# A change to a kernel

A Trainium2 kernel in Tile. Each change is traced through the code before it is run; then its result is given, and at the end why.

## The inputs

From the reference program:

~~~python
D_MODEL = 1024
BATCH = 1
SEQ = 512
DEPTH = 1
N_MIXERS = 2
EXPAND = 2
BRANCH = EXPAND * D_MODEL
EPS = 1e-6
DA_HEAD = 64
DA_HEADS = BRANCH // (2 * DA_HEAD)
DA_VDIM = 2 * DA_HEAD
Q_BLOCK = 128
S5_GROUP = 16
S5_GROUPS = BRANCH // S5_GROUP
S5_STATE = 64
S5_CHUNK = 128
DT_MIN = 1e-3
DT_MAX = 1e-1
POOL_WINDOWS = (2, 4, 8, 16)
POOL_GROUPS = len(POOL_WINDOWS)
POOL_GROUP_DIM = D_MODEL // 8
POOL_WIDTH = POOL_GROUPS * POOL_GROUP_DIM
DN_HEAD_DIM = 128
DN_HEADS = D_MODEL // 128
DN_WIDTH = DN_HEADS * DN_HEAD_DIM
CONV_WIDTH = 4
CHUNK = 64
FFN_HIDDEN = ((8 * D_MODEL // 3) + 127) // 128 * 128
N_SUBLAYERS = 3
RMS_EPS = 1e-6
L2_EPS = 1e-6
MIX_IN_SIZES = (POOL_WIDTH, DN_WIDTH, DN_WIDTH, DN_WIDTH, DN_WIDTH, DN_HEADS, DN_HEADS, D_MODEL, D_MODEL)
MIX_IN_WIDTH = int(sum(MIX_IN_SIZES))
MIX_IN_SPLITS = tuple(int(s) for s in np.cumsum(MIX_IN_SIZES)[:-1])
_drawn_inputs = setup_inputs
def setup_inputs(seed=0):
    out = dict(first_inputs(seed))
    for name, value in second_inputs(seed + 1).items():
        if name != "x":
            out[name + "_2"] = value
    return out
def setup_inputs(seed=0):
    import zlib
    import numpy as np
    out = dict(_drawn_inputs(seed))
    spreads = {}
    factors = {'l0_norm_g': 3.021,
     'l0_q_norm_g': 5.514,
     'l0_k_norm_g': 7.018,
     'l0_lam_q1': 200.0,
     'l0_lam_k2': 3.317,
     'l0_head_norm_g': 5.757,
     'ada_b_2': 7.054,
     'norm_g_2': 3.883,
     'a_log_2': 3.242,
     'dn_norm_g_2': 23.126,
     'pool_scale_2': 12.499}
    for name, (base, spread) in spreads.items():
        noise = np.random.default_rng([zlib.crc32(name.encode()), seed]).standard_normal(out[name].shape)
        drawn = base * np.exp(spread * noise) if base else spread * noise
        out[name] = __import__('jax').numpy.asarray(drawn.astype(out[name].dtype))
    for name, factor in factors.items():
        out[name] = (out[name] * factor).astype(out[name].dtype)
    return out
~~~

## The kernel

This version passes the check below. Parts that the changes do not touch are left out, as marked.

~~~python
import math
import heapq
from contextlib import ExitStack
import concourse.bass as bass
import concourse.tile as tile
from concourse import mybir
from concourse._compat import with_exitstack
F32 = mybir.dt.float32
F32R = mybir.dt.float32r
AF = mybir.ActivationFunctionType
ALU = mybir.AluOpType
AX = mybir.AxisListType
P = 128
S = 512
NT = S // P
D = 1024
KD = D // P
EPS = 1e-6
NEG = -3.0e38
DA_HEADS = 16
BRANCH = 2048
LAM0 = 0.8 - 0.6
SLOPES = [2.0 ** (-8.0 * (i + 1) / DA_HEADS) for i in range(DA_HEADS)]
FFN = 2816
KF = FFN // P
SLOTS = 61
PRIO = 300
DL = dict(ada=25.0, qk=10.0, p0=10.0, wt=6.0, o=14.0, U=10.0, hn=8.0, lev=3.5, ch=2.2, cs=20.0, po=8.0, pr=18.0, T=3.0, hi=0, pairs=1)
ORDER = ("M1", "M4", "M6", "M7", "M5", "M2", "M3")
AHEAD = {"M6": ("M2",)}
TOTAL = [80, 80, 80, 60]
EXTRA = [4, 0, 0, 0, 0, 0, 0, 0]
class Net:
    def __init__(self, ctx, tc, a):
        self.tc, self.nc, self.a = tc, tc.nc, a
        nc = self.nc
        pool = lambda name, bufs=1, **k: ctx.enter_context(tc.tile_pool(name=name, bufs=bufs, **k))
        self.const = pool("const")
        self.hp = pool("hp")
        self.wp = pool("wp", 4)
        self.wk = pool("wk", SLOTS)
        self.sp = pool("sp", 4)
        self.dram = pool("dram", 1, space=bass.MemoryType.DRAM)
        self.ps = pool("ps", 1, space=bass.MemoryType.PSUM)
        self.now, self.seq, self.tasks = 0.0, 0, []
        self.mod, self.ada_queue, self.ada_busy, self.scratch, self.early = {}, [], False, None, []
        self.ident = self.const.tile([P, P], F32, name="ident")
        self.mhalf = self.const.tile([P, 8], F32, name="mhalf")
        nc.vector.memset(self.mhalf, -0.5)
        self.x = [None] * NT
    def later(self, delay, fn):
        heapq.heappush(self.tasks, (self.now + delay, self.seq, fn))
        self.seq += 1
    def spend(self, us):
        self.now += us
        while self.tasks and self.tasks[0][0] <= self.now:
            self.run(heapq.heappop(self.tasks)[2])
    def run_until(self, cond):
        while not cond():
            due, _, fn = heapq.heappop(self.tasks)
            self.now = max(self.now, due)
            self.run(fn)
    def run(self, fn):
        if DL["hi"]:
            with self.tc.high_priority(offset=DL["hi"]):
                fn()
        else:
            fn()
    def mm(self, out, a, b, start=True, stop=True, onto=False):
        self.nc.tensor.matmul(out, a, b, start=start, stop=stop, skip_group_check=onto)
        n = math.prod(b.shape[1:])
        self.now += 0.00167 * n if b.dtype == F32 else max(0.107, 0.00042 * n)
    def mm3(self, out, a, b, first, last, onto=False):
        self.mm(out, a[0], b[0], first, False, onto)
        self.mm(out, a[0], b[1], False, False, onto)
        self.mm(out, a[1], b[0], False, last, onto)
    def transpose4(self, out, src):
        for j in range(4):
            self.nc.tensor.transpose(out[:, j * P:(j + 1) * P], src(j), self.ident)
            self.now += 0.11
    def bank(self, name):
        return self.ps.tile([P, 512], F32, tag="b", name=name, bufs=8)
    def tile(self, name, dt=F32):
        return self.wk.tile([P, 512], dt, tag="w", name=name)
    def split(self, hi, lo, src):
        return (self.nc.scalar.copy(hi, src),
                self.nc.vector.tensor_tensor(lo, src, hi.bitcast(F32), op=ALU.subtract))
    def raw_w(self, src, kk, nn):
        raw = self.wp.tile([P, kk, nn], F32, tag="raw", name="raw", bufs=3)
        self.nc.sync.dma_start(raw, src.rearrange("(k p) n -> p k n", p=P))
        return raw
    def load_w(self, src, kk, nn):
        if self.early:
            return self.early.pop(0)
        return self.split_w(self.raw_w(src, kk, nn))
    def split_w(self, raw, pin=False):
        _, kk, nn = raw.shape
        hi = self.wp.tile([P, kk, nn], F32R, tag="whi", name="whi")
        lo = self.wp.tile([P, kk, nn], F32R, tag="wlo", name="wlo")
        ins = self.split(hi, lo, raw)
        if pin:
            for i in ins:
                self.tc.keep_in_program_order(i)
        return hi, lo
    def bcast(self, dst, row, eng=None):
        (eng or self.nc.gpsimd).dma_start(dst, row.unsqueeze(0).broadcast_to([P, row.shape[0]]))
    def load_x(self, t):
        self.x[t] = [self.tile("x") for _ in range(2)]
        for i in range(2):
            self.nc.sync.dma_start(self.x[t][i], self.a["x"][0, t * P:(t + 1) * P, i * 512:i * 512 + 512])
    def gemm_tok(self, act, kt, w, evict, tail=0, before=None):
        banks = {}
        ng = kt // 2
        def part(g, wt, t):
            if t not in banks:
                banks[t] = self.bank("acc")
            for j in range(2):
                k = 2 * g + j
                self.mm3(banks[t], act(k, t), (wt[0][:, j, :], wt[1][:, j, :]), k == 0, k == kt - 1)
                self.spend(0)
            if g == ng - 1:
                evict(t, banks[t])
        load = lambda g: self.load_w(w[g * 256:(g + 1) * 256, :], 2, 512)
        if ng <= 4 and not tail and DL["pairs"]:
            wts = [load(g) for g in range(ng)]
            for t0 in (0, 2):
                for g in range(ng):
                    for t in (t0, t0 + 1):
                        part(g, wts[g], t)
            return
        for g in range(ng - tail):
            wt = load(g)
            for t in range(NT):
                part(g, wt, t)
        if tail:
            wts = [load(g) for g in range(ng - tail, ng)]
            for t in range(NT):
                if before:
                    before(t)
                for i, wt in enumerate(wts):
                    part(ng - tail + i, wt, t)
    def gemm_feat(self, w, evict):
        banks = [self.bank("acc") for _ in range(2)]
        for g in range(2):
            hi, lo = self.load_w(w[g * 512:(g + 1) * 512, :], 4, 256)
            for n in range(2):
                for j in range(4):
                    k = 4 * g + j
                    c = slice(n * P, (n + 1) * P)
                    self.mm3(banks[n], (hi[:, j, c], lo[:, j, c]), self.hmov(k), k == 0, k == KD - 1)
                    self.spend(0)
                if g == 1:
                    evict(n, banks[n])
    def gemm_col(self, w, kt, mov, evict):
        hi, lo = self.load_w(w, kt, P)
        b = self.bank("acc")
        for k in range(kt):
            self.mm3(b, (hi[:, k, :], lo[:, k, :]), mov(k), k == 0, k == kt - 1)
            self.spend(0)
        evict(b)
    def gemm_quad(self, sta, evicts):
        banks = [self.bank("acc") for _ in range(4)]
        for half in range(2):
            self.run_until(lambda: self.ready >= 2 * half + 2)
            c = slice(256 * half, 256 * half + 256)
            for n in range(4):
                for k in range(KD):
                    self.mm3(banks[n][:, c], sta[n](k), tuple(h[:, k, c] for h in self.hT), k == 0, k == KD - 1)
                    self.spend(0)
                if half:
                    evicts[n](banks[n])
    MOVING = dict(M1="B11", M2="B21", M3="B22", M4="T4", M5="T1", M6="T2", M7="T3")
    PLACE = dict(M1=(0, 0), M2=(0, 0), M6=(1, 0), M7=(1, 1), M4=(2, 0), M5=(2, 1), M3=(2, 1))
    def quarter(self, src):
        if self.half is None:
            self.half = [self.wp.tile([P, 8, P], F32R, tag=n, name=n) for n in ("whi", "wlo")]
            hi, lo = (x[:, 0:4] for x in self.half)
        else:
            hi, lo = (x[:, 4:8] for x in self.half)
            self.half = None
        self.split(hi, lo, src)
        return hi, lo
    def fast_load(self, w):
        nc = self.nc
        raw = [self.wp.tile([P, 4, 256], F32, tag="raw", name="raw", bufs=3) for _ in range(2)]
        for g in range(2):
            nc.sync.dma_start(raw[g], w[g * 512:(g + 1) * 512, :].rearrange("(k p) n -> p k n", p=P))
        a11, a21, a12, a22 = (raw[i][:, :, c:c + P] for i in range(2) for c in (0, P))
        S1, S2, S3, S4 = (self.tile(f"S{i + 1}").rearrange("p (k n) -> p k n", k=4) for i in range(4))
        sub = lambda o, x, y, op=ALU.subtract, e=nc.vector: e.tensor_tensor(o, x, y, op=op)
        sub(S3, a11, a21, e=nc.gpsimd)
        sub(S1, a21, a22, ALU.add, nc.gpsimd)
        sub(S2, S1, a11)
        sub(S4, a12, S2, e=nc.gpsimd)
        return dict(M1=a11, M2=a12, M3=S4, M4=a22, M5=S1, M6=S2, M7=S3)
    def fast_feat(self, jobs):
        nc = self.nc
        self.half = None
        st = []
        two = lambda x: x.rearrange("p (b n) -> p b n", b=2)
        twice = lambda x: x.unsqueeze(1).broadcast_to([P, 2, 256])
        def load(i):
            st.append(dict(w=self.fast_load(jobs[i][0]), banks={}, st={}))
        def mul(i, m):
            d, need = st[i], self.MOVING[m]
            b, half = self.PLACE[m]
            if b not in d["banks"]:
                d["banks"][b] = self.bank("acc")
            out = d["banks"][b][:, 256 * half:256 * half + 256]
            self.run_until(lambda: self.parts.get(need, 0) >= 2)
            for x in AHEAD.get(m, ()) + (m,):
                if x not in d["st"]:
                    d["st"][x] = self.quarter(d["w"][x])
            hi, lo = d["st"][m]
            onto = m in ("M2", "M3")
            for k in range(4):
                self.mm3(out, (hi[:, k, :], lo[:, k, :]), self.quads[need](k), k == 0 and not onto, k == 3, onto)
                self.spend(0)
        def ends(i, m):
            d, bk = st[i], st[i]["banks"]
            add = lambda o, x, y: nc.vector.tensor_tensor(o, x, y, op=ALU.add)
            if m == "M1":
                d["u"], d["d0"], d["d1"] = self.tile("u"), self.tile("d0"), self.tile("d1")
                nc.scalar.copy(d["u"][:, :256], bk[0][:, :256])
            elif m == "M6":
                add(d["u"][:, 256:], d["u"][:, :256], bk[1][:, :256])
            elif m == "M7":
                add(d["u"][:, :256], d["u"][:, 256:], bk[1][:, 256:])
            elif m == "M5":
                add(two(d["d1"]), twice(d["u"][:, :256]), two(bk[2]))
            elif m == "M3":
                add(d["d0"][:, 256:], d["u"][:, 256:], bk[2][:, 256:])
                jobs[i][1](bk[0][:, :256], d["d0"], d["d1"])
        for q in self.late:
            self.later(0.2, lambda q=q: q[3](*q[:3]))
        for i in range(len(jobs)):
            load(i)
            for m in ORDER:
                mul(i, m)
                ends(i, m)
    def hact(self, k, t):
        return tuple(h[:, k, t * P:(t + 1) * P] for h in self.hT)
    def hmov(self, k):
        return self.hT[0][:, k, :], self.hT[1][:, k, :]
    def rstd(self, ssq, n, count):
        nc = self.nc
        ms = self.sp.tile([P, 8], F32, tag="ms", name="ms")
        nc.vector.tensor_scalar(ms[:, :n], ssq, 1.0 / count, EPS, op0=ALU.mult, op1=ALU.add)
        r = self.sp.tile([P, 8], F32, tag="rs", name="rs")
        nc.gpsimd.tensor_tensor(r[:, :n], ms[:, :n], self.mhalf[:, :n], op=ALU.pow)
        return r[:, :n]
    def norm_start(self, gain, shift, quads=False):
        self.scratch = None
        self.hT = [self.hp.tile([P, KD, S], F32R, tag=f"hT{i}", name=f"hT{i}") for i in range(2)]
        self.gain, self.shift, self.ready = gain, shift, 0
        if not quads:
            return self.norm_tile
        self.parts, self.rows_, self.quads, self.extra, self.late = {}, {}, {}, {}, []
        self.inside = dict(B11=(0, 0), B21=(4, 0), B12=(0, 256), B22=(4, 256), T1=(0, 256))
        for q, (k0, c) in self.inside.items():
            self.quads[q] = lambda k, k0=k0, c=c: tuple(h[:, k0 + k, c:c + 256] for h in self.hT)
        for q in ("T3", "T2", "T4"):
            x = [[self.tile(q, F32R).rearrange("p (k n) -> p k n", k=2) for _ in range(2)] for _ in range(2)]
            self.extra[q] = x
            self.quads[q] = lambda k, x=x: tuple(h[k // 2][:, k % 2, :] for h in x)
        return self.quad_tile
    def norm_reset(self):
        self.ssq = [self.sp.tile([P, 2], F32, tag="ssq", name="ssq") for _ in range(NT)]
    def norm_half(self, t, half):
        self.nc.scalar.activation(self.tile("tmp"), self.x[t][half], AF.Square,
                                  accum_out=self.ssq[t][:, half:half + 1])
    def norm_rstd(self, t):
        s = self.ssq[t]
        self.nc.vector.tensor_tensor(s[:, 0:1], s[:, 0:1], s[:, 1:2], op=ALU.add)
        return self.rstd(s[:, 0:1], 1, D)
    def norm_rows(self, t, r, half):
        nc = self.nc
        h = self.tile("hn")
        nc.vector.scalar_tensor_tensor(h, self.x[t][half], r, self.gain[half], op0=ALU.mult, op1=ALU.mult)
        if self.shift is not None:
            (nc.gpsimd if half else nc.vector).tensor_tensor(h, h, self.shift[half], op=ALU.add)
        return h
    def norm_tile(self, t, delay=None):
        delay = DL["hn"] if delay is None else delay
        r = self.norm_rstd(t)
        for half in range(2):
            h = self.norm_rows(t, r, half)
            def go(half=half, h=h):
                b = self.bank("sc")
                self.transpose4(b, lambda j: h[:, j * P:(j + 1) * P])
                ks = slice(4 * half, 4 * half + 4)
                ts_ = slice(t * P, (t + 1) * P)
                with self.tc.high_priority(offset=PRIO):
                    self.split(self.hT[0][:, ks, ts_], self.hT[1][:, ks, ts_], b.rearrange("p (k n) -> p k n", k=4))
                self.ready += half
            self.later(delay + 1.3 * half, go)
    def quad_tile(self, t):
        nc = self.nc
        r = self.norm_rstd(t)
        h0, h1 = (self.norm_rows(t, r, half) for half in range(2))
        def go(q, h, t):
            b = self.bank("sc")
            self.transpose4(b, lambda j: h[:, j * P:(j + 1) * P])
            c = slice(t % 2 * P, t % 2 * P + P)
            b4 = b.rearrange("p (k n) -> p k n", k=4)
            with self.tc.high_priority(offset=PRIO):
                if q in ("T2", "T3", "T4"):
                    hi, lo = self.extra[q]
                    for i in range(2):
                        self.split(hi[i][:, :, c], lo[i][:, :, c], b4[:, 2 * i:2 * i + 2])
                else:
                    k0, c0 = self.inside[q]
                    cs = slice(c0 + c.start, c0 + c.stop)
                    self.split(self.hT[0][:, k0:k0 + 4, cs], self.hT[1][:, k0:k0 + 4, cs], b4)
            self.parts[q] = self.parts.get(q, 0) + 1
            self.ready += q in ("B21", "B22")
        if t < 2:
            self.rows_[t] = h0, h1
            parts = (("B11", h0), ("B21", h1))
        else:
            p0, p1 = self.rows_[t - 2]
            T = {q: self.tile(q) for q in ("T1", "T2", "T3", "T4")}
            sub = lambda o, x, y, e=nc.vector: e.tensor_tensor(T[o], x, y, op=ALU.subtract)
            sub("T3", h1, h0, nc.gpsimd)
            sub("T1", h0, p0)
            sub("T2", h1, T["T1"])
            sub("T4", p1, T["T2"])
            parts = [("B12", h0), ("B22", h1)] + [(q, T[q]) for q in ("T3", "T2", "T4")]
            self.late.append(("T1", T["T1"], t, go))
        for i, (q, h) in enumerate(parts):
            self.later(DL["hn"] + 1.3 * i + (DL["T"] if q[0] == "T" else 0), lambda q=q, h=h: go(q, h, t))
    def gated_add(self, gate, squares, then=None):
        nc = self.nc
        def evict(half, t, bank):
            if half and then:
                with self.tc.high_priority(offset=PRIO):
                    finish(half, t, bank)
                    then(t)
            else:
                finish(half, t, bank)
        def finish(half, t, bank):
            if gate is None:
                nc.vector.tensor_tensor(self.x[t][half], bank, self.x[t][half], op=ALU.add)
            else:
                tmp = self.tile("tmp")
                nc.vector.tensor_tensor(tmp, bank, gate[half], op=ALU.mult)
                nc.vector.tensor_tensor(self.x[t][half], self.x[t][half], tmp, op=ALU.add)
            if squares:
                self.norm_half(t, half)
        return evict
    def ada_init(self):
        nc = self.nc
        self.silu_c = self.const.tile([P, KD], F32, name="silu_c")
        e = self.sp.tile([P, KD], F32, tag="ms", name="ec")
        nc.scalar.activation(e, self.cols[:, 3:11], AF.Exp, scale=-1.0)
        nc.vector.tensor_scalar(e, e, 1.0, None, op0=ALU.add)
        nc.vector.reciprocal(e, e)
        nc.vector.tensor_tensor(self.silu_c, self.cols[:, 3:11], e, op=ALU.mult)
        self.ones = self.const.tile([P, P], F32R, name="ones")
        nc.vector.tensor_scalar(self.ones, self.ident, 0.0, 1.0, op0=ALU.mult, op1=ALU.add)
    def ada(self, s, kind, step, scratch=False):
        nc, a = self.nc, self.a
        dst = self.mod[s, kind] = [None, None]
        if scratch:
            if self.scratch is None:
                self.scratch = [self.hp.tile([P, KD, S], dt, tag=f"hT{i}", name=f"ada{i}") for i, dt in ((0, F32), (1, F32R))]
                self.turn = {}
            sc = self.scratch
        def tile_(name, dt=F32, places=None):
            if not scratch:
                return self.tile(name, dt)
            n = self.turn[name] = self.turn.get(name, -1) + 1
            return sc[0 if dt == F32 else 1][:, places[n % len(places)], :]
        def one(k, half, acc):
            c0 = s * 3 * D + kind * D + half * 512
# ... lines 376 to 385 left out
            ab = self.tile("ab")
            self.bcast(ab, a["ada_b_2"][0, c0:c0 + 512])
            gb = None
            if kind == 1:
                gb = tile_("gb", places=(4, 5))
                self.bcast(gb, a["norm_g_2"][0, s, half * 512:half * 512 + 512])
            hi, lo = tile_("ahi", F32R, (0, 1)), tile_("alo", F32R, (2, 3))
            self.split(hi, lo, acc)
            self.later(DL["ada"], lambda: go(half, hi, lo, ab, gb))
            if half == 0:
                self.later(step, lambda: one(0, 1, None))
            else:
                self.ada_busy = False
                self.later(step, self.ada_next)
        def go(half, hi, lo, ab, gb):
            b = self.bank("sc")
            self.mm(b, self.ones, hi, True, False)
            self.mm(b, self.ones, lo, False, True)
            nc.vector.tensor_tensor(ab, b, ab, op=ALU.add)
            if kind == 1:
                nc.vector.scalar_tensor_tensor(ab, ab, 1.0, gb, op0=ALU.add, op1=ALU.mult)
            if kind == 2 and s != 1:
                nc.vector.tensor_scalar(ab, ab, 0.5, None, op0=ALU.mult)
            dst[half] = ab
        self.ada_queue.append(lambda: one(0, 0, None))
        self.ada_next()
    def ada_next(self):
        if self.ada_queue and not self.ada_busy:
            self.ada_busy = True
            self.ada_queue.pop(0)()
    def ada_wait(self, *need):
        self.run_until(lambda: all(self.mod[n][1] is not None for n in need))
    def attention_layer(self):
        nc, a, sp = self.nc, self.a, self.sp
        small = lambda name, n=1: self.const.tile([P, n], F32, name=name)
# ... lines 421 to 423 left out
        for t in range(NT):
            self.load_x(t)
            if t < 3:
                raws.append(self.raw_w(w[t * 256:t * 256 + 256, 0:512], 2, 512))
            if t == 0:
                nc.sync.dma_start(self.ident, a["k_ident"])
                gain = [self.tile("gain") for _ in range(2)]
# ... lines 431 to 435 left out
            self.norm_tile(t, 2.6 * t)
            if t < len(raws):
                early.append(self.split_w(raws[t], True))
        self.early = early
        d3 = self.tile("d3")
# ... lines 441 to 456 left out
        q_, k_, v_, z_, o_, og_, av_ = {}, {}, {}, {}, {}, {}, {}
        done = dict(attn=-1, og=0)
        def qk(g, which, tail=0):
            dst = [[self.tile("qkT", F32R) for _ in range(4)] for _ in range(2)]
            los = [self.tile("qkl", F32R) for _ in range(4)]
# ... lines 462 to 464 left out
            def across(out, src):
                nc.sync.dma_start(out.bitcast(F32), src.bitcast(F32))
            def evict(t, bank):
                raw = self.tile("qraw")
                nc.scalar.copy(raw, bank)
                sq = self.tile("sq")
                nc.scalar.activation(sq, raw, AF.Square)
                ss = sp.tile([P, 8], F32, tag="ss8", name="ss8")
                nc.vector.tensor_reduce(ss, sq.rearrange("p (h d) -> p h d", d=64), axis=AX.X, op=ALU.add)
                r = self.rstd(ss, 8, 64)
                r3 = raw.rearrange("p (h d) -> p h d", d=64)
                nc.gpsimd.tensor_tensor(r3, r3, r.unsqueeze(2).broadcast_to([P, 8, 64]), op=ALU.mult)
                self.later(DL["qk"] + 1.5 * t, lambda: trans(t, raw))
            def trans(t, raw):
                b = self.bank("tr")
# ... lines 480 to 502 left out
        def vg(g):
            v_[g] = [self.tile("v") for _ in range(NT)]
            self.gemm_tok(self.hact, KD, w[:, 2 * BRANCH + g * 512:2 * BRANCH + g * 512 + 512],
                          lambda t, bank: nc.scalar.copy(v_[g][t], bank))
        def zg(g):
            z = [self.tile("z") for _ in range(4)]
            for i in range(2):
                c0 = 3 * BRANCH + g * 512 + i * 256
                self.gemm_feat(w[:, c0:c0 + 256], lambda n, bank: nc.scalar.copy(z[2 * i + n], bank))
            for t in z:
                nc.scalar.activation(t, t, AF.Silu)
            z_[g] = z
            for i in range(4):
                if 4 * g + i in o_:
                    self.later(2.0 + 1.5 * i, lambda h=4 * g + i: og(h))
        def attn(g, total):
            step = [total / 4 * f for f in (0.13, 0.20, 0.29, 0.38)]
            def head(h):
                bias = self.tile("bias")
                nc.scalar.mul(bias, d3, SLOPES[h])
                st = sp.tile([P, 2, NT], F32, tag="st", name="st")
                rs = sp.tile([P, 2, NT], F32, tag="rsum", name="rsum")
                unit(h, 0, bias, st, rs)
            def unit(h, b, bias, st, rs):
                L = P * (b + 1)
                (qs, _), (ks, kl) = q_[g], k_[g]
                hs = slice(h % 4 * P, h % 4 * P + P)
                W = max(L, 256)
                mx = sp.tile([P, 2], F32, tag="mx", name="mx")
                p_ = []
                for m in range(2):
# ... lines 534 to 537 left out
                    pt = self.tile(f"p{m}")
                    nc.vector.tensor_tensor_reduce(pt[:, :L], s[:, :L], bias[:, S - L:], scale=1.0, scalar=NEG,
                                                   op0=ALU.add, op1=ALU.max, accum_out=mx[:, m:m + 1])
                    p_.append(pt)
                nc.vector.tensor_scalar(mx, mx, -1.0, None, op0=ALU.mult)
                for m in range(2):
                    nc.scalar.activation(p_[m][:, :L], p_[m][:, :L], AF.Exp, bias=mx[:, m:m + 1],
                                         accum_out=st[:, m, b:b + 1])
                nc.vector.reciprocal(rs[:, :, b], st[:, :, b])
                co = sp.tile([P, 1], F32, tag="co", name="co")
                nc.vector.scalar_tensor_tensor(co, st[:, 0, b:b + 1], nlam, rs[:, 1, b:b + 1], op0=ALU.mult, op1=ALU.mult)
                nc.vector.scalar_tensor_tensor(p_[0][:, :L], p_[1][:, :L], co, p_[0][:, :L], op0=ALU.mult, op1=ALU.add)
                self.later(DL["p0"] + b, lambda: trans(h, b, p_[0], rs))
                if b < NT - 1:
                    self.later(step[b], lambda: unit(h, b + 1, bias, st, rs))
                elif h % 4 < 3:
                    self.later(step[b], lambda: head(h + 1))
            def trans(h, b, p0, rs):
                tr = self.bank("tr")
                for c in range(b + 1):
                    nc.tensor.transpose(tr[:, c * P:(c + 1) * P], p0[:, c * P:(c + 1) * P], self.ident)
                    self.now += 0.11
                wt = self.tile("wt")
                nc.scalar.copy(wt[:, :P * (b + 1)], tr[:, :P * (b + 1)])
                self.later(DL["wt"], lambda: weigh(h, b, wt, rs))
            def weigh(h, b, wt, rs):
                if b == 0:
                    av_[h] = self.bank("av")
                av = av_[h]
                for c in range(b + 1):
                    self.mm(av[:, b * P:(b + 1) * P], wt[:, c * P:(c + 1) * P], v_[g][c][:, h % 4 * P:(h % 4 + 1) * P], c == 0, c == b)
                if b < NT - 1:
                    return
                o = self.tile("o")
# ... lines 572 to 574 left out
                sq = self.tile("sq")
                nc.scalar.activation(sq, o, AF.Square)
                ss = sp.tile([P, NT], F32, tag="ss4", name="ss4")
# ... lines 578 to 581 left out
                if g in z_:
                    self.later(DL["o"], lambda: og(h))
                if h % 4 == 3:
                    done["attn"] = g
            head(4 * g)
        def og(h):
            tr = self.bank("tr")
            self.transpose4(tr, lambda b: o_[h][:, b * P:(b + 1) * P])
            f = self.tile("ogf")
            nc.vector.scalar_tensor_tensor(f, tr, hg, z_[h // 4][h % 4], op0=ALU.mult, op1=ALU.mult)
            og_[h] = (self.tile("oghi", F32R), self.tile("oglo", F32R))
            self.split(*og_[h], f)
            done["og"] += 1
        def wo(g, ng=1, then=None):
            act = lambda k, t: tuple(o[:, t * P:(t + 1) * P] for o in og_[4 * g + k])
            need = lambda t: self.run_until(lambda: done["og"] >= 4 * (g + ng))
            if ng == 1:
                need(0)
            for half in range(2):
                ev = self.gated_add(None, then, self.lazily(then) if half and then else None)
                cs = slice(half * 512, half * 512 + 512)
                self.gemm_tok(act, 4 * ng, a["l0_w_out"][g * 512:(g + ng) * 512, cs], lambda t, b: ev(half, t, b),
                              2 * ng if half and then else 2 * (ng - 1), need)
        def attn_done(g):
            self.run_until(lambda: done["attn"] >= g)
        qk(0, 0, 4)
        qk(0, 1)
        self.ada_init()
        vg(0)
        attn(0, TOTAL[0])
        zg(0)
        self.ada(0, 0, 6)
        qk(1, 0)
        qk(1, 1)
        vg(1)
        attn_done(0)
        attn(1, TOTAL[1])
        zg(1)
        self.ada(0, 1, 6)
        qk(2, 0)
        qk(2, 1)
        vg(2)
        attn_done(1)
# ... lines 625 to 627 left out
        wo(0)
        qk(3, 0)
        qk(3, 1)
        vg(3)
        attn_done(2)
        attn(3, TOTAL[3])
        self.ada(0, 2, 3)
        wo(1)
        zg(2)
# ... lines 637 to 639 left out
    def ffn(self, s, win, wout, nxt):
        nc = self.nc
        sg, gT, gs = {}, {}, {}
        def gate(i):
            def done(bank, d0, d1):
                for o, d in ((d0[:, :256], bank), (d1, d1), (d0[:, 256:], d0[:, 256:])):
                    nc.scalar.activation(o, d, AF.Silu)
                sg[i] = d0, d1
            return done
        def up(i):
            def done(bank, *d):
                c = slice(0, 256), slice(256, 512)
                nc.vector.tensor_tensor(d[0][:, c[0]], bank, sg[i][0][:, c[0]], op=ALU.mult)
                nc.gpsimd.tensor_tensor(d[1], d[1], sg[i][1], op=ALU.mult)
                nc.gpsimd.tensor_tensor(d[0][:, c[1]], d[0][:, c[1]], sg[i][0][:, c[1]], op=ALU.mult)
                for n in range(2):
                    gT[2 * i + n] = d[n]
            return done
        if s == 2:
            self.ada(2, 2, 3.0)
        wts = [self.load_w(win[g * 512:(g + 1) * 512, c0:c0 + 256], 4, 256) for c0 in (0, FFN) for g in range(2)]
        sta = lambda n: lambda k: tuple(x[:, k % 4, n % 2 * P:n % 2 * P + P] for x in wts[n // 2 * 2 + k // 4])
        first = [self.tile("d0") for _ in range(2)]
        sg[0] = first
        def ev_up(n, bank):
            gT[n] = sg[0][n]
            nc.vector.tensor_tensor(gT[n], bank, gT[n], op=ALU.mult)
# ... lines 667 to 671 left out
        def act(k, t):
            if k not in gs:
                gs[k] = self.tile("gs", F32R), self.tile("gs", F32R)
                self.split(*gs[k], gT[k])
            return tuple(g[:, t * P:(t + 1) * P] for g in gs[k])
        if s == 0:
            self.ada(1, 0, 2.5, True)
            self.ada(1, 1, 2.5, True)
        self.ada_wait((s, 2))
        self.norm_reset()
# ... lines 682 to 684 left out
    def lazily(self, make):
        fn = []
        def call(t):
            if not fn:
                fn.append(make())
            fn[0](t)
        return call
    def next_norm(self, s):
        self.ada_wait((s, 0), (s, 1))
        return self.norm_start(self.mod[s, 1], self.mod[s, 0], s != 1)
    def mixer(self):
        nc, a, sp = self.nc, self.a, self.sp
        H = 8
        win = a["mix_w_in_2"][0]
        C = self.const
        sl = lambda t: slice(t * P, (t + 1) * P)
        ch = lambda x: x.rearrange("p (t n) -> p t n", t=NT)
        bc4 = lambda x: x.unsqueeze(2).broadcast_to([P, NT, P])
        small = lambda name, n=NT: sp.tile([P, n], F32, tag=f"sm{n}", name=name, bufs=24 if n == NT else 4)
        cst = self.tile("cst")
# ... lines 705 to 711 left out
        Q_ = [self.tile(f"Q{i}") for i in range(3)]
        for q in Q_:
            nc.gpsimd.memset(q, 0.0)
        G = lambda name: C.tile([P, H, NT], F32, name=name)
        beta, gc, egc = G("beta"), G("gc"), G("egc")
        gdram = self.dram.tile([H, S], F32, name="gdram")
        fl = lambda x: x.rearrange("p h t -> p (h t)")
        st = {"gates": False, "qkv": -1, "delta": -1, "og": 0}
        def ev_ba(bank):
            ba = self.tile("ba")
            nc.scalar.copy(ba[:16], bank[:16, :])
            self.later(1.5, lambda: ba_trans(ba))
        def ba_trans(ba):
# ... lines 725 to 729 left out
            work = self.tile("gwork")
# ... lines 731 to 753 left out
            def cumsum():
                cs = self.bank("sc")
                self.mm(cs[:, :32], tri, fl(y))
                nc.vector.tensor_copy(fl(gc), cs[:, :32])
                nc.scalar.activation(egc, gc, AF.Exp)
                self.later(1.0, rows)
            def rows():
                tr2 = self.bank("sc")
                nc.tensor.transpose(tr2[:32, :P], fl(gc), self.ident)
                gt = self.tile("gt")
                nc.vector.tensor_copy(gt[:32, :P], tr2[:32, :P])
                nc.gpsimd.dma_start(gdram.rearrange("h (t n) -> (h t) n", n=P), gt[:32, :P])
                st["gates"] = True
            self.later(DL["cs"], cumsum)
        conv_out = {}
        def ev_conv(n):
            def ev(bank):
                r = self.tile("cvr")
                nc.scalar.copy(r, bank)
                y = self.tile("cvy")
                nc.scalar.activation(y, bank, AF.Copy, scale=cw[:, 3, n:n + 1])
                for j in (1, 2, 3):
                    nc.vector.scalar_tensor_tensor(y[:, j:], r[:, :S - j], cw[:, 3 - j, n:n + 1], y[:, j:],
                                                   op0=ALU.mult, op1=ALU.add)
                nc.scalar.activation(y, y, AF.Silu)
                conv_out[n] = y
            return ev
        def conv(n):
            self.gemm_col(win[:, 512 + n * P:512 + (n + 1) * P], KD, self.hmov, ev_conv(n))
        def mm4(out, a_, b_, t0=0, cols=lambda x: x):
            for t in range(t0, NT):
                self.mm(cols(out[:, sl(t)]), a_[:, sl(t)], cols(b_[:, sl(t)]))
        def delta(h):
            yq, yk, yv = conv_out[h], conv_out[8 + h], conv_out[16 + h]
            d = {}
            def decays():
                row = self.tile("row")
                self.bcast(row, gdram[h], nc.gpsimd)
                E, ET, er = self.tile("E"), self.tile("ET"), self.tile("er")
                nc.vector.tensor_tensor(ch(E), ch(row), bc4(gc[:, h, :]), op=ALU.subtract)
                ekd = small("ekd")
                nc.vector.tensor_tensor(ekd, ch(row)[:, :, P - 1], gc[:, h, :], op=ALU.subtract)
                nc.gpsimd.affine_select(ch(ET), ch(E), [[0, NT], [1, P]], ALU.is_ge, NEG, base=0, channel_multiplier=-1)
                nc.gpsimd.affine_select(ch(E), ch(E), [[0, NT], [-1, P]], ALU.is_gt, -NEG, base=0, channel_multiplier=1)
                egl = small("egl")
                d.update(E=E, ET=ET, qd=er, egl=egl, ekd=ekd)
                self.later(4.0, lambda: exps(row, E, ET, er, egl, ekd))
            def exps(row, E, ET, er, egl, ekd):
                nc.scalar.activation(er, row, AF.Exp)
                nc.scalar.activation(egl, ch(row)[:, :, P - 1], AF.Exp)
                nc.scalar.activation(ekd, ekd, AF.Exp)
                nc.scalar.activation(ET, ET, AF.Exp)
                nc.scalar.activation(E, E, AF.Exp, scale=-1.0)
                nc.vector.tensor_tensor(er, yq, er, op=ALU.mult)
            def products():
# ... lines 809 to 811 left out
                kt = self.tile("kt")
                nc.scalar.copy(kt, trk)
                sq = self.tile("sq")
                nc.scalar.activation(sq, trk, AF.Square)
                nc.vector.tensor_reduce(ssq[:, NT:], ch(sq), axis=AX.X, op=ALU.add)
                trq = self.bank("sc")
                self.transpose4(trq, lambda t: yq[:, sl(t)])
                sq = self.tile("sq")
                nc.scalar.activation(sq, trq, AF.Square)
                nc.vector.tensor_reduce(ssq[:, 0:NT], ch(sq), axis=AX.X, op=ALU.add)
                nc.vector.tensor_scalar(ssq, ssq, EPS, None, op0=ALU.add)
                r = small("rqk", 2 * NT)
# ... lines 824 to 833 left out
            def products2():
# ... lines 835 to 839 left out
                substitution()
                qk = self.bank("sc")
                mm4(qk, yk, yq)
                nc.vector.tensor_tensor(ET, qk, ET, op=ALU.mult)
                kd = self.tile("kd")
                nc.vector.tensor_tensor(ch(kd), ch(kt), bc4(d["ekd"]), op=ALU.mult)
                nc.vector.tensor_tensor(ch(kt), ch(kt), bc4(d["bB"]), op=ALU.mult)
                d["kd"] = kd
                self.later(2.0, values)
            def values():
                trv = self.bank("sc")
                self.transpose4(trv, lambda t: yv[:, sl(t)])
                vb = self.tile("vb")
                for t in range(NT):
                    nc.scalar.activation(vb[:, sl(t)], trv[:, sl(t)], AF.Copy, scale=d["bv"][:, t:t + 1])
                d["vb"] = vb
            def substitution():
                A = d["E"]
                tmp = self.tile("abd")
                nc.vector.tensor_tensor(ch(tmp), ch(A), bmask.unsqueeze(1).broadcast_to([P, NT, P]), op=ALU.mult)
                Ac = sp.tile([P, NT, 16], F32, tag="Ac", name="Ac", bufs=1)
                nc.vector.tensor_reduce(Ac, tmp.rearrange("p (t b j) -> p t j b", t=NT, b=8), axis=AX.X, op=ALU.add)
                La = [self.tile("La").rearrange("p (i t j) -> p i t j", i=8, t=NT) for _ in range(2)]
                xs = sp.tile([P, NT, 16], F32, tag="xs", name="xs", bufs=1)
                pr = sp.tile([P, NT, 16], F32, tag="pr", name="pr", bufs=1)
                nc.vector.tensor_copy(xs, delta0.unsqueeze(1).broadcast_to([P, NT, 16]))
                def shuffles(i0):
                    for i in range(max(i0, 1), i0 + 4):
                        nc.vector.stream_shuffle(La[i // 8][:, i % 8], Ac, [i] * 16 + [16 + i] * 16)
                    self.later(0.7, (lambda: shuffles(i0 + 4)) if i0 < 12 else (lambda: solve(0)))
                def solve(j0):
                    for j in range(j0, min(j0 + 3, 15)):
                        for i0, i1, L in ((j + 1, 8, La[0]), (max(j + 1, 8), 16, La[1])):
                            if i0 < i1:
                                o8 = i0 // 8 * 8
                                nc.vector.tensor_tensor(pr[:, :, i0:i1], L[:, i0 - o8:i1 - o8, :, j].rearrange("p i t -> p t i"),
                                                        xs[:, :, j:j + 1].broadcast_to([P, NT, i1 - i0]), op=ALU.mult)
                        nc.vector.tensor_tensor(xs[:, :, j + 1:], xs[:, :, j + 1:], pr[:, :, j + 1:], op=ALU.subtract)
                    self.later(0.7, (lambda: solve(j0 + 3)) if j0 < 12 else expand)
                def expand():
                    U = self.tile("U")
                    b8 = lambda x, n: x.unsqueeze(n).broadcast_to([P, NT, 8, 16])
                    nc.vector.tensor_tensor(U.rearrange("p (t b i) -> p t b i", t=NT, b=8), b8(xs, 2),
                                            b8(bmask.rearrange("p (b i) -> p b i", b=8), 1), op=ALU.mult)
                    d["U"] = U
                    self.later(DL["U"], lambda: inverse(0))
                self.later(2.0, lambda: shuffles(0))
            def inverse(lev):
                s = 16 << lev
                odd = lambda x: x.rearrange("p (u two s) -> p u two s", two=2, s=s)[:, :, 1, :]
                A, U, Q = d["E"], d["U"], Q_[lev]
                qp = self.bank("sc")
                mm4(qp, A, U, cols=odd)
                na = 4 // (1 << lev)
                msk = mq[lev].rearrange("p (a s) -> p a s", s=s).unsqueeze(1).broadcast_to([P, NT, na, s])
                v4 = lambda x: x.rearrange("p (t a two s) -> p t a two s", t=NT, two=2, s=s)[:, :, :, 1, :]
                nc.vector.tensor_tensor(v4(Q), v4(qp), msk, op=ALU.mult)
                xp = self.bank("sc")
                self.transpose4(xp, lambda t: U[:, sl(t)])
                X = self.tile("X")
                nc.scalar.copy(X, xp)
                def second():
                    up = self.bank("sc")
                    mm4(up, X, Q, cols=odd)
                    nc.vector.tensor_tensor(odd(U), odd(U), odd(up), op=ALU.subtract)
                    self.later(DL["lev"], (lambda: inverse(lev + 1)) if lev < 2 else weights)
                self.later(DL["lev"], second)
            def weights():
                wp_ = self.bank("sc")
                mm4(wp_, d["kt"], d["U"], 1)
                wT = self.tile("wT")
                nc.scalar.mul(wT[:, P:], wp_[:, P:], -1.0)
                d["wT"] = wT
                d["ob"] = self.bank("acc")
                self.later(DL["lev"], lambda: chunk(0, None))
            def chunk(t, S_):
                vp = self.bank("tr")
                self.mm(vp[:, :P], d["U"][:, sl(t)], d["vb"][:, sl(t)], True, t == 0)
                if t:
                    self.mm(vp[:, :P], d["wT"][:, sl(t)], S_, False, True)
                vn = sp.tile([P, P], F32, tag="vn", name="vn", bufs=2)
                nc.scalar.copy(vn, vp[:, :P])
                self.later(DL["ch"], lambda: chunk2(t, S_, vn))
            def chunk2(t, S_, vn):
                ob = d["ob"]
# ... lines 925 to 927 left out
                if t < NT - 1:
                    up = self.bank("av")
                    self.mm(up[:, :P], d["kd"][:, sl(t)], vn)
                    nS = sp.tile([P, P], F32, tag="S", name="S", bufs=2)
                    if t:
                        nc.vector.scalar_tensor_tensor(nS, S_, d["egl"][:, t:t + 1], up[:, :P], op0=ALU.mult, op1=ALU.add)
                    else:
                        nc.vector.tensor_copy(nS, up[:, :P])
                    self.later(DL["ch"], lambda: chunk(t + 1, nS))
                else:
                    finish()
            def finish():
                o = self.tile("o")
                nc.scalar.copy(o, d["ob"])
                sq = self.tile("sq")
                nc.scalar.activation(sq, o, AF.Square)
                so, rs = small("so"), d["rqs"]
                nc.vector.tensor_reduce(so, ch(sq), axis=AX.X, op=ALU.add)
                nc.vector.tensor_tensor(so, so, rs, op=ALU.mult)
                nc.vector.tensor_tensor(so, so, rs, op=ALU.mult)
                r = self.rstd(so, NT, P)
                nc.gpsimd.tensor_tensor(rs, rs, r, op=ALU.mult)
                nc.gpsimd.tensor_tensor(ch(o), ch(o), bc4(rs), op=ALU.mult)
                st["delta"] = h
                self.later(DL["o"], lambda: gate(o))
            def gate(o):
                tr = self.bank("sc")
                self.transpose4(tr, lambda t: o[:, sl(t)])
                nc.vector.scalar_tensor_tensor(og_[h], tr, dng, og_[h], op0=ALU.mult, op1=ALU.mult)
                st["og"] += 1
            self.later(0.0, decays)
            self.later(7.0, products)
        og_ = {}
        def zcol(h):
            og_[h] = self.tile("z")
            self.gemm_col(win[:, 3584 + h * P:3584 + (h + 1) * P], KD, self.hmov,
                          lambda bank: nc.scalar.activation(og_[h], bank, AF.Silu))
        yT, m1 = {}, {}
        def pool_branch(g):
            W = 16
            s0 = self.tile("xp")
            self.gemm_col(win[:, g * P:(g + 1) * P], KD, self.hmov, lambda bank: nc.scalar.copy(s0, bank))
            cur = s0
            for i in range(g + 1):
                nx = self.tile("xw")
# ... lines 973 to 976 left out
            po = self.tile("po")
            rcnt = rcnt_[:, 16 * g:16 * g + 16]
            nc.vector.tensor_tensor(po[:, :W], cur[:, :W], rcnt, op=ALU.mult)
            nc.vector.tensor_tensor(po[:, :W], po[:, :W], s0[:, :W], op=ALU.subtract)
            nc.vector.scalar_tensor_tensor(po[:, W:], cur[:, W:], 2.0 ** -(g + 1), s0[:, W:], op0=ALU.mult, op1=ALU.subtract)
            pw = self.tile("pw")[:, :P]
            nc.gpsimd.dma_start(pw, a["pool_w_2"][0, g])
            def go():
                b = self.bank("av")
                self.mm(b, pw, po)
                nc.vector.tensor_scalar(po, b, psc[:, g:g + 1], None, op0=ALU.mult)
                yT[g] = (self.tile("yT", F32R), self.tile("yT", F32R))
                self.split(*yT[g], po)
            self.later(DL["po"], go)
        def gcol(n):
            m1[n] = self.tile("m1")
            self.gemm_col(win[:, 4624 + n * P:4624 + (n + 1) * P], KD, self.hmov,
                          lambda bank: nc.scalar.activation(m1[n], bank, AF.Sigmoid))
        def yacol(n):
            self.gemm_col(a["pool_proj_2"][0, :, n * P:(n + 1) * P], 4, lambda k: yT[k],
                          lambda bank: nc.vector.tensor_tensor(m1[n], bank, m1[n], op=ALU.mult))
# ... lines 998 to 1002 left out
        def scol(n):
            sg[n] = self.tile("sg")
            c0 = 5648 + n * P
            self.gemm_col(win[:, c0:c0 + P], KD, self.hmov, lambda bank: nc.scalar.activation(sg[n], bank, AF.Sigmoid))
# ... lines 1007 to 1009 left out
        for h in range(H):
# ... lines 1011 to 1016 left out
            if h == 0:
                self.run_until(lambda: st["gates"])
            self.later(DL["pr"], lambda h=h: delta(h))
        for f in rest[:-KD]:
            f()
        self.ada(1, 2, 2.5)
        self.ada(2, 0, 2.5)
        self.ada(2, 1, 2.5)
        for f in rest[-KD:]:
            f()
        for n in range(KD):
            yacol(n)
        self.run_until(lambda: st["og"] == H)
        oT = [self.hp.tile([P, KD, S], F32R, tag=f"hT{i}", name=f"oT{i}") for i in range(2)]
        for h in range(H):
            self.split(oT[0][:, h, :], oT[1][:, h, :], og_[h])
        mT = {}
        for n in range(KD):
            def ev(bank):
                nc.vector.tensor_tensor(sg[n], bank, sg[n], op=ALU.mult)
                nc.vector.tensor_tensor(sg[n], sg[n], m1[n], op=ALU.add)
                mT[n] = (self.tile("mT", F32R), self.tile("mT", F32R))
                self.split(*mT[n], sg[n])
# ... lines 1040 to 1047 left out
    def final(self, out):
        nc = self.nc
        gain = [self.tile("gain") for _ in range(2)]
        for i in range(2):
            self.bcast(gain[i], self.a["final_g_2"][i * 512:i * 512 + 512])
        self.gain, self.shift = gain, None
        def store(t):
            r = self.norm_rstd(t)
            for half in range(2):
                h = self.norm_rows(t, r, half)
                nc.sync.dma_start(out[0, t * P:(t + 1) * P, half * 512:half * 512 + 512], h)
        return store
@with_exitstack
def tile_kernel(ctx, tc, out, **a):
    net = Net(ctx, tc, a)
    with tc.manual_schedule(engines={tc.nc.tensor.engine}):
        net.attention_layer()
        net.ffn(0, a["ffn1_w_in_2"][0], a["ffn1_w_out_2"][0], lambda: net.next_norm(1))
        net.mixer()
        net.ffn(2, a["ffn2_w_in_2"][0], a["ffn2_w_out_2"][0], lambda: net.final(out))
_INS = [
# ... lines 1069 to 1071 left out
_ROWS = ["l0_lam_q1", "l0_lam_k1", "l0_lam_q2", "l0_lam_k2", "a_log_2", "dt_bias_2"]
_SMALL = _ROWS + ["l0_q_norm_g", "l0_k_norm_g", "l0_head_norm_g", "c_2", "conv_w_2", "dn_norm_g_2", "pool_scale_2"]
def constants():
# ... lines 1075 to 1077 left out
    d = p + (S - P) - np.arange(S)[None, :]
    def pairs(s):
        m = (p // s % 2 == 0) & (f // s == p // s + 1)
        return m.reshape(P, -1, 2, s)[:, :, 1, :].reshape(P, 64)
    c = {
        "k_ident": p == f,
        "k_d3": np.where(d >= 0, -d, NEG),
        "k_mix": np.concatenate([p <= f, p // 16 == f // 16] + [pairs(s) for s in (16, 32, 64)], 1),
    }
    return {n: np.ascontiguousarray(v.astype(np.float32)) for n, v in c.items()}
def packed(inputs):
# ... lines 1089 to 1092 left out
    cols = [
        np.tile(g["l0_q_norm_g"], 2)[:, None], np.tile(g["l0_k_norm_g"], 2)[:, None], g["l0_head_norm_g"][:, None],
# ... lines 1095 to 1100 left out
def kernel(**inputs):
# ... lines 1102 to 1106 left out
    data = {n: np.ascontiguousarray(inputs[n]) for n in _INS}
    data.update(constants())
    data.update(packed(inputs))
    for n, v in data.items():
        arrays[f"in_{n}_dram"] = v
        aps[n] = nc.dram_tensor(f"in_{n}_dram", v.shape, mybir.dt.from_np(v.dtype), kind="ExternalInput").ap()
    out = nc.dram_tensor("out_0_dram", (1, S, D), F32, kind="ExternalOutput").ap()
# ... lines 1114 to 1118 left out
~~~

## The check

Each version is built for the chip and then run in the instruction-level simulator with its race detector on. The run must end, and the outputs must be finite and agree with the reference within bounds. A version can fail by a data race, a semaphore race, a deadlock, NaN or inf, wrong values, a read of memory that it has not written, or a refusal by the build. The simulator fills memory that was never written with NaN and refuses most reads of bytes that still belong to an earlier tile. Tile gives a tile its slot at its first write; tiles of one tag take their slots in the order in which the code first writes them, while other ready work may be reordered; a deadlock over slots is found when the kernel is built.

## Change 1, to the kernel above

~~~diff
--- before.py
+++ after.py
@@ -25,8 +25,8 @@
 KF = FFN // P
 SLOTS = 61
 PRIO = 300
-DL = dict(ada=25.0, qk=10.0, p0=10.0, wt=6.0, o=14.0, U=10.0, hn=8.0, lev=3.5, ch=2.2, cs=20.0, po=8.0, pr=18.0, T=3.0, hi=0, pairs=1)
-ORDER = ("M1", "M4", "M6", "M7", "M5", "M2", "M3")
+DL = dict(ada=25.0, qk=10.0, p0=10.0, wt=6.0, o=14.0, U=10.0, hn=8.0, lev=3.5, ch=2.2, cs=20.0, po=8.0, pr=18.0, T=3.0, hi=0, pairs=1, la=1)
+ORDER = ["M1", "M4", "M7", "M6", "M5", "M2", "M3"]
 AHEAD = {"M6": ("M2",)}
 TOTAL = [80, 80, 80, 60]
 EXTRA = [4, 0, 0, 0, 0, 0, 0, 0]
@@ -233,9 +233,11 @@
                 jobs[i][1](bk[0][:, :256], d["d0"], d["d1"])
         for q in self.late:
             self.later(0.2, lambda q=q: q[3](*q[:3]))
+        load(0)
         for i in range(len(jobs)):
-            load(i)
-            for m in ORDER:
+            for n, m in enumerate(ORDER):
+                if n == DL["la"] and i + 1 < len(jobs):
+                    load(i + 1)
                 mul(i, m)
                 ends(i, m)
     def hact(self, k, t):
~~~

### Trace

1. The diff in order.
 - `DL` gains `la=1`; no buffer is touched.
 - `ORDER` becomes a list with M7 before M6. This touches the turn of banks, of `whi`/`wlo` halves (`quarter`), and of the updates to tile `u` in `ends`.
 - `fast_feat`: `load(0)` comes before the loop, and `load(i + 1)` at `n == 1` inside job i. This touches tag `raw` (3 slots), tag `w` (61 slots, four S tiles), `st` and the sync queue.

2. Does `st` stay indexed correctly? `load(0)` appends st[0]. Job 0 at n=1 appends st[1], before job 1 reads it; the last job skips the load. `mul(i, m)` and `ends(i, m)` therefore find the right entry on first, middle and last trips.

3. Is there room in `raw`? Each load writes two raws and 3 slots exist. By the generator `for i in range(2) for c in (0, P)`, raw[0] holds a11 and a21, raw[1] holds a12 and a22. At n=1 of job i, M1's split of a11 has been written in the code. The readers of raw[0] are that split and the S1, S2, S3 arithmetic, all already issued. The new raw[0] takes the third slot, and the new raw[1] takes the slot of the old raw[0]. The old raw[1] stays for M4 and for M2, whose split is pulled ahead at M6. No later reader of the old raw[0] exists, so no cycle forms here.

4. Do the weight halves still pair up? `quarter` calls now run M1, M4 | M7, M2 | M6, M5 | M3 and the next job's M1. Each pair uses one slot of four in `whi` and `wlo`. M2 sits in pair two and is multiplied before M3 opens pair four. That is within four slots.

5. Are the PSUM flags still sound? M7 goes to bank 1 columns 256:512, M6 to columns 0:256. The Trainium skill's PSUM page says a starting matmul clears bits over the whole bank and quadrants, but not data. M7's four steps of k are complete when M6 starts, so its data survives. M4 completes before M5 starts in bank 2. M3 accumulates on M5's set bits, and M2 on M1's in bank 0. `run_until` for T3 and T2 only needs queued `go` tasks, and T3 is queued before T2.

6. How much does tag `w` grow? Four S tiles of the next job are live alongside those of the current one. In the late jobs, about 20 `gT`, 2 `sg`, 1 `u`, 8 S, 12 T-quadrant tiles, 8 `x` and a few modulation tiles come to the low or middle fifties, below 61. Part of `ffn` is left out, so the sum is not exact, but the printed lines show no cycle.

7. Who writes each half of `u` before it is read? `ends` is unchanged:
 - M1: `d["u"], d["d0"], d["d1"] = self.tile("u"), ...`, then `nc.scalar.copy(d["u"][:, :256], bk[0][:, :256])`. Only columns 0:256 are written.
 - M6: `add(d["u"][:, 256:], d["u"][:, :256], bk[1][:, :256])`, the first writer of columns 256:512.
 - M7: `add(d["u"][:, :256], d["u"][:, 256:], bk[1][:, 256:])`, which reads columns 256:512.
 For job 0 the new sequence is M1, M4 (no branch), M7, M6. At M7, columns 256:512 of `u` have no writer. The tile is a fresh one for each job, so job 1 and the last job do the same.

8. Could another line fill that half first? `d0` and `d1` are separate tiles, M5 only reads `u[:, :256]`, and the callbacks receive `bk[0]`, `d0` and `d1`. Nothing printed inside `fast_feat` writes `u[:, 256:]` before M7. Slots of tag `w` have been reused many times since attention, so the bytes belong to an earlier tile, which the simulator refuses to read. Had they been virgin, the read would be of NaN fill.

9. What would the values be otherwise? M7 was meant to add to M1+M6; it would store stale+M7 into `u[:, :256]`, and M6 would add onto that. So `d1` and both uses of `u` would be wrong too. This comes after the refused read.

10. Weighing: the early load closes on the raw count and probably on slots. The unwritten half of `u`, read at M7 in the first job of the first ffn, is certain on every schedule and is met first. The lesser risk is slot exhaustion in tag `w` at build. The forecast is a refused read of memory not written by its tile.

Verdict before the run: it reads memory that it has not written, or goes out of bounds (chance of passing: 2 in 100).

### Result

The version read memory that it had not written, or went out of bounds.

~~~text
RuntimeError: Attempt to read data for sbuf tensor u_6625 (id: 1234) accessed memory that's potentially conflicting with
  - oghi_5636 (line 84, id: 1093)
~~~

## Trying a fix

Step 7 found this fault. `u_6625` is the tile `u`, whose columns 256:512 branch M7 reads before M6 writes them; `oghi_5636` is the earlier tile whose bytes lie there. The repair must sum M6 first while M7 stays multiplied first, so both additions go into branch M6.

~~~diff
--- before.py
+++ after.py
@@ -225,5 +225,4 @@
             elif m == "M6":
                 add(d["u"][:, 256:], d["u"][:, :256], bk[1][:, :256])
-            elif m == "M7":
                 add(d["u"][:, :256], d["u"][:, 256:], bk[1][:, 256:])
             elif m == "M5":
~~~

At M6 both halves of bank 1 are complete, since M6's start clears bits and not M7's data. Columns 256:512 of `u` become M1+M6, then 0:256 become M1+M6+M7, before M5 and M3 read them. The multiplication order and the early load stay. The hidden risk is tag `w`: a late job with eight S tiles comes to about 53 of 61, and the left-out part of `ffn` keeps the start of the first job less certain. Chance of passing: 85 in 100.

The patched version passed the check.

The run confirms that M7 may be multiplied before M6 when both additions wait for M6, and that tag `w` has room for the early load; the patched version was not run on a chip. The patch cures the fault and keeps the whole change. It gives up freedom in `ORDER`: branch M6 now also reads M7's half of bank 1, so M7 must stay ahead of M6. The try's "must" is too strong. Branch M7 could instead write M1+M7 into columns 256:512 of `u`, and branch M6 could then add M6 to each half, provided that M5 and M3 swapped the halves that they read. That form was not run.

## Why change 1 failed

The rule is in the code (write before read within a fresh tile) and in the stated check, which refuses most reads of an earlier tile's bytes. The old `ORDER` protected these lines by placing M6 first. A chip would be harmed too (not run): M7 would store old data plus its product over M1's value. M6 and M5 would then build on that sum.

The trace in hindsight. The forecast was right, and by the true cause. Step 7 decided it.

Step 8 overstates with "have been reused many times since attention". The reported bytes still belong to a tile of attention's `og`, so the message shows no later owner for them. The conclusion holds.

Step 6 is an estimate that rests partly on left-out lines of `ffn`. The failing version built and reached the simulator, and the patched version keeps the early `load(i + 1)` and the order of the products and passes, so the doubts of steps 3 to 6 about slots, half pairing and PSUM flags are settled for the check. That the read falls in the first job is likely; the message does not say.

To carry over. When a change reorders steps that read and write parts of one tile, list for each step the columns it reads and writes, and check that each part has a writer before its first read under the new order.
